# A change to a kernel

A Trainium2 kernel in raw Bass. Each change is traced through the code before it is run; then its result is given, and at the end why.

## The inputs

From the reference program:

~~~python
D_MODEL = 1024
BATCH = 1
SEQ = 1024
DEPTH = 2
DEC_BATCH = 8
DEC_SEQ = 1
PAST_LEN = 1024
PAGE_SIZE = 128
S5_WIDTH = D_MODEL // 2
S5_GROUP = 16
S5_GROUPS = S5_WIDTH // S5_GROUP
S5_STATE = 64
MLSTM_WIDTH = D_MODEL - S5_WIDTH
MLSTM_HEAD_DIM = 128
MLSTM_HEADS = MLSTM_WIDTH // MLSTM_HEAD_DIM
MLSTM_CHUNK = 64
ATT_HEAD_DIM = 128
ATT_HEADS = D_MODEL // ATT_HEAD_DIM
ATT_KV_HEADS = 2
ATT_GROUP = ATT_HEADS // ATT_KV_HEADS
ATT_WIDTH = ATT_HEADS * ATT_HEAD_DIM
IDX_HEADS = 8
IDX_DIM = 64
TOPK_MAX = 256
Q_BLOCK = 128
D_FF = 4 * D_MODEL
EPS = 1e-6
IN0_SIZES = (S5_WIDTH, MLSTM_WIDTH, MLSTM_WIDTH, MLSTM_WIDTH, MLSTM_WIDTH, MLSTM_HEADS, MLSTM_HEADS)
IN1_SIZES = (ATT_WIDTH, ATT_KV_HEADS * ATT_HEAD_DIM, ATT_KV_HEADS * ATT_HEAD_DIM, IDX_HEADS * IDX_DIM, IDX_DIM, IDX_HEADS)
IN0_WIDTH = sum(IN0_SIZES)
IN1_WIDTH = sum(IN1_SIZES)
kernel_name = "hybrid_s5_mlstm_dsa_decoder_step"
~~~

The reference program's inputs, by name, type and shape:

~~~text
x_prompt: float32 [1, 1024, 1024]
x_sample: float32 [8, 1, 1024]
state_s5_re: float32 [8, 32, 64]
state_s5_im: float32 [8, 32, 64]
state_mlstm_c: float32 [8, 4, 128, 128]
state_mlstm_n: float32 [8, 4, 128]
state_mlstm_m: float32 [8, 4]
cache_k: float32 [80, 128, 2, 128]
cache_v: float32 [80, 128, 2, 128]
cache_kidx: float32 [80, 128, 64]
page_table: int32 [8, 8]
norm_mix: float32 [2, 1024]
norm_mlp: float32 [2, 1024]
norm_final: float32 [1024]
w_in0: float32 [1024, 2568]
s5_lam_re: float32 [32, 64]
s5_lam_im: float32 [32, 64]
s5_log_dt: float32 [32]
s5_b_re: float32 [32, 64, 16]
s5_b_im: float32 [32, 64, 16]
s5_c_re: float32 [32, 16, 64]
s5_c_im: float32 [32, 16, 64]
s5_d: float32 [512]
w_glu: float32 [512, 512]
b_glu: float32 [512]
b_igate: float32 [4]
b_fgate: float32 [4]
w_out0: float32 [1024, 1024]
w_in1: float32 [1024, 2120]
w_out1: float32 [1024, 1024]
w_up: float32 [2, 1024, 4096]
w_down: float32 [2, 4096, 1024]
~~~

## The kernel

This version passes the check below. Parts that the changes do not touch are left out, as marked.

~~~python
import math
from contextlib import ExitStack
import concourse.bass as bass
import concourse.mybir as mybir
F32 = mybir.dt.float32
F32R = mybir.dt.float32r
I32 = mybir.dt.int32
ALU = mybir.AluOpType
ACT = mybir.ActivationFunctionType
AX_X = mybir.AxisListType.X
P = 128
D = 1024
KT = D // P
T = 1024
B = 8
N = T + B
CHUNKS = 3
CH = N // CHUNKS
TB = T // P
FF_GROUPS = 4
EPS = 1e-6
S5_W = 512
G = 32
GC = 16
GS = 64
SC = 8
NC = T // SC
YW = NC + 1 + B
UW = YW + B
BW = UW + 1
QUAD = 4
MH = 4
DH = 128
MC = 128
# ... lines 35 to 39 left out
IDIM = 64
# ... lines 41 to 48 left out
        self.sem = ctx.enter_context(nc.semaphore(name))
        self.stage = stage
        self.counts = []
    def at(self, n):
        return n + sum(count for stage, count in self.counts if stage < self.stage.now)
    def passed(self, n):
        self.counts.append((self.stage.now, n))
# ... lines 56 to 58 left out
class Tiles:
    pass
# ... lines 61 to 78 left out
class Machine:
    def __init__(self, ctx, nc, ins, outs):
        self.nc, self.ctx = nc, ctx
# ... lines 82 to 88 stand in the diff
        self.layer = 0
        self.resid = sb("resid", [P, KT, N])
        self.inv_rms = sb("inv_rms", [P, N])
# ... lines 92 to 102 left out
        self.s5_d, self.b_glu, self.g_final = self.vecs[:, 32:36], self.vecs[:, 36:40], self.vecs[:, 40:48]
# ... lines 104 to 106 left out
        self.ps = [self.ps_pair[b // 2][:, (b % 2) * 512:(b % 2) * 512 + 512] for b in range(8)]
        def signal(name):
            return Signal(ctx, nc, name, self.stage)
# ... lines 110 to 112 left out
        self.set_free = signal("set_free")
# ... lines 114 to 124 left out
        self.stored = signal("stored")
# ... lines 126 to 129 left out
        self.pe_a = signal("pe_a")
# ... lines 131 to 134 left out
        self.act_a = signal("act_a")
        self.act_b = signal("act_b")
        self.act_c = signal("act_c")
        self.act_d = signal("act_d")
# ... lines 139 to 150 left out
        self.dve_a = signal("dve_a")
        self.dve_b = signal("dve_b")
        self.dve_c = signal("dve_c")
        self.dve_d = signal("dve_d")
        self.dve_e = signal("dve_e")
# ... lines 156 to 166 left out
        self.ring_out = [signal("ring_out0"), signal("ring_out1")]
# ... lines 168 to 172 left out
        self.k_out = signal("k_out")
        self.mt_in = signal("mt_in")
        self.scanned = signal("scanned")
# ... lines 176 to 193 stand in the diff
    parts = []
    for stage in stages:
        m.stage.now += 1
        m.part = Part(m.stage.now)
        stage(m)
        m.part.tiles = m.placed()
        parts.append(m.part)
    m.part = None
    def run(engine, name):
        for part in parts:
            m.stage.now = part.number
            m.place(part.tiles)
            if name in part.programs:
                part.programs[name](engine)
    with m.nc.Block() as block:
        @block.sync
        def _(sp):
            run(sp, "sync")
        @block.gpsimd
        def _(pool):
            run(pool, "gpsimd")
        @block.tensor
        def _(pe):
            run(pe, "tensor")
        @block.scalar
        def _(act):
            run(act, "scalar")
        @block.vector
        def _(dve):
            run(dve, "vector")
def place_wide(m, name="proj", rows=20):
    m.proj = m.tile(m.right, name, [P, rows, N], side="right")
def place_in(m, layer):
# ... lines 227 to 230 left out
    if layer == 0:
        m.gates = m.tile(m.right, "gates", [36, 1, N], side="right")
# ... lines 233 to 235 left out
        place_wide(m, rows=IN1_ROWS)
# ... lines 237 to 240 left out
    m.last_hi = m.tile(m.left, "in_last_hi", [P, KT, m.last_width])
    m.last_lo = m.tile(m.left, "in_last_lo", [P, KT, m.last_width])
    if layer == 0:
        m.last_raw = m.tile(m.left, "in_last_raw", [P, KT, m.last_width])
        m.ring = [m.tile(m.left, f"in_ring{slot}_", [P, N]) for slot in range(2)]
        m.s5_work = m.tile(m.left, "s5_work", [P, 1, 16660])
        return
    m.last_raw = m.keys[:, 0, 2 * N:2 * N + KT * m.last_width].rearrange("p (k n) -> p k n", k=KT)
    m.sq = [m.keys[:, 0, N * i:N * i + N] for i in range(2)]
# ... lines 250 to 260 stand in the diff
    m.hidden = m.tile(m.left, "hidden", [P, KT, N])
def place_out(m):
    m.left.close()
# ... lines 264 to 267 left out
    m.x_hi = m.tile(m.left, "out_x_hi", [P, KT, N])
    m.x_lo = m.tile(m.left, "out_x_lo", [P, KT, N])
    m.relu = m.sq = [m.tile(m.left, f"relu_{slot}_", [P, N])[:] for slot in range(2)]
# ... lines 271 to 273 left out
def token_cols(n):
    return slice(n * CH, (n + 1) * CH)
def phase_load_x(m):
# ... lines 277 to 283 left out
    with nc.Block() as block:
# ... lines 285 to 304 left out
        def _(pe):
            pe.wait_ge(m.consts_set.sem, m.consts_set.at(1))
            for t in range(TB):
# ... lines 308 to 312 left out
                last.then_inc(m.pe_a.sem, 1)
# ... lines 314 to 319 left out
        def _(act):
# ... lines 321 to 328 left out
            act.wait_ge(m.dve_b.sem, m.dve_b.at(1))
# ... lines 330 to 335 left out
        def _(dve):
            V = nc.vector
            V.memset(m.inv_rms[:, 0:1], 0.0).then_inc(m.set_free.sem, 2)
            V.memset(m.inv_rms[:, 1:2], 0.0).then_inc(m.unit_done.sem, 2)
            V.memset(m.inv_rms[:, 2:3], 0.0).then_inc(m.w_split.sem, 2)
            V.memset(ssq, 1.0).then_inc(m.dve_b.sem, 1)
            for t in range(TB):
                dve.wait_ge(m.pe_a.sem, m.pe_a.at(t + 1))
# ... lines 344 to 380 left out
        last = m.nc.gpsimd.tensor_tensor(parts(lo[:, k]), x[:, k], hi[:, k], ALU.subtract)
# ... lines 382 to 388 left out
def unit_matmuls(pe, m, slot, j, x_hi, x_lo, ready=None):
# ... lines 390 to 395 left out
        last = product_parts(m.nc, banks, m.w_hi[:, slot, k, :], m.w_lo[:, slot, k, :], x_hi[:, k], x_lo[:, k],
                             k == 0, k == KT - 1)
# ... lines 398 to 405 left out
def low_tile(dve, m, x_hi, x_lo, gain, k, before=0):
# ... lines 407 to 409 left out
def square_tile(act, m, k, before=0):
# ... lines 411 to 413 left out
def add_square(dve, m, k, before=0):
# ... lines 415 to 429 left out
def last_tile_dve(dve, m, gain):
# ... lines 431 to 434 left out
        ins = m.nc.vector.tensor_scalar(m.inv_rms[:, token_cols(c)], m.ps[6 + c % 2][:, 0:CH], 1.0 / D, EPS, ALU.mult, ALU.add)
# ... lines 436 to 438 left out
    m.nc.vector.reciprocal(m.inv_rms[:], m.inv_rms[:]).then_inc(m.mean_set.sem, 1)
# ... lines 440 to 461 left out
def tile_final(eng, m, u):
    eng.wait_ge(m.set_free.sem, m.set_free.at(u + 3))
class Carver:
    def __init__(self, tile):
        self.flat = tile.rearrange("p a n -> p (a n)")
        self.at = 0
    def take(self, *shape, parts=P):
        n = math.prod(shape)
        ap = self.flat[0:parts, self.at:self.at + n]
        self.at += n
        assert self.at <= self.flat.shape[1], self.at
        names = "abcd"[:len(shape)]
        spec = " ".join(names)
        return ap if len(shape) == 1 else ap.rearrange(f"p ({spec}) -> p {spec}", **dict(zip(names[1:], shape[1:])))
def s5_tiles(m):
# ... lines 477 to 484 left out
    at = a.at
# ... lines 486 to 497 left out
    early = Carver(m.s5_work[:, :, at:])
    s.e = early.take(G, P)
    early = Carver(m.s5_work[:, :, at:])
# ... lines 501 to 503 left out
    early = Carver(m.s5_work[:, :, at_table:])
# ... lines 505 to 522 left out
def side_schedule():
    at = {}
# ... lines 525 to 532 left out
    for b, slot in enumerate(((11, 6), (12, 1), (12, 6), (13, 3), (15, 5), (16, 0), (16, 4), (17, 1))):
        put(*slot, "swap_in", b)
    for b, slot in enumerate(((12, 3), (13, 0), (13, 5), (14, 0), (16, 2), (16, 7), (17, 4), (17, 7))):
        put(*slot, "swap_out", b)
    for i, slot in enumerate(((14, 4), (14, 6), (15, 0), (15, 1), (15, 2), (17, 2), (17, 5), (17, 6), (18, 1), (18, 4),
                              (18, 6))):
        put(*slot, "y", i)
    put(19, 0, "fin", 0)
    put(3, 5, "c", 0)
    put(3, 7, "c", 1)
    order = [("lam", 0), ("s0", 0)]
# ... lines 544 to 549 stand in the diff
    w_out = m.ins["w_out0"].rearrange("(k p) n -> p k n", p=P)
    place_in(m, 0)
    s = s5_tiles(m)
    wg = m.last_raw[:]
    units = 20
    side_at, side_order, side_no = side_schedule()
    tri = triples()
    TWO_PI = 2 * math.pi
# ... lines 558 to 561 left out
    fin = s.spare[:, 0:3 * P]
# ... lines 563 to 567 left out
    def done(eng, *task):
        eng.wait_ge(m.side_done.sem, m.side_done.at(side_no[task] + 1))
# ... lines 570 to 573 left out
        eng.wait_ge(f.sem, f.at(n // 2 + 1))
    def both_freed(eng, *task):
        freed(eng, side_no[task])
# ... lines 577 to 583 stand in the diff
            nc.gpsimd.memset(s.u[:, :, NC:UW], 0.0).then_inc(m.u_clear.sem, 1)
            nc.gpsimd.memset(s.swap, 0.0)
            nc.gpsimd.memset(s.zeros, 0.0)
# ... lines 587 to 595 left out
            for u in range(1, units + 1):
                if u == 2:
                    pool.wait_ge(m.dma_d.sem, m.dma_d.at(32))
                    split(pool, m, wg, m.last_hi[:], m.last_lo[:]).then_inc(m.pool_a.sem, 1)
# ... lines 600 to 606 left out
        def _(sp):
            def load(u):
                load_unit(sp, m, u % 2, u // 2, w_in[:, :, u * P:u * P + P])
            def store(u):
                if u < 16:
                    sp.wait_ge(m.set_free.sem, m.set_free.at(u + 3))
# ... lines 613 to 615 left out
                sp.dma_start(dst, m.ring[u % 2][:]).then_inc(m.ring_out[u % 2].sem, 16)
            for half in (top, bot):
                sp.dma_start(s.lam_rows[:, 0, half], m.ins["s5_lam_re"]).then_inc(m.dma_a.sem, 16)
                sp.dma_start(s.lam_rows[:, 1, half], m.ins["s5_lam_im"]).then_inc(m.dma_a.sem, 16)
# ... lines 620 to 627 left out
            for part, name in enumerate(("re", "im")):
                for half in (top, bot):
                    sp.dma_start(s.b_in[half, part], m.ins["s5_b_" + name].rearrange("g s c -> s g c")
                                 ).then_inc(m.dma_e.sem, 16)
            sp.dma_start(m.spill, m.resid[:]).then_inc(m.x_stored.sem, 16)
# ... lines 633 to 636 left out
            load(2)
            load(3)
            for u in range(units):
# ... lines 640 to 645 stand in the diff
                sp.wait_ge(m.ring_out[slot].sem, m.ring_out[slot].at(16 * units // 2))
        @block.tensor
        def _(pe):
# ... lines 649 to 681 left out
            def k(half):
                begin("k", half)
                pe.wait_ge(m.e_set.sem, m.e_set.at(G // QUAD))
# ... lines 685 to 706 left out
            def y(i):
                begin("y", i)
                if i == 0:
                    pe.wait_ge(m.mt_in.sem, m.mt_in.at(16 * SC))
                    pe.wait_ge(m.s0_placed.sem, m.s0_placed.at(1))
                pe.wait_ge(m.turned_back.sem, m.turned_back.at((tri[i][1] - 1) // QUAD + 1))
# ... lines 713 to 717 left out
            def final(_):
                begin("fin", 0)
                pe.wait_ge(m.turned_back.sem, m.turned_back.at(G // QUAD))
# ... lines 721 to 745 left out
            pe.wait_ge(m.set_free.sem, m.set_free.at(units + 1))
# ... lines 747 to 749 left out
            last.then_inc(m.pe_a.sem, 1)
        @block.scalar
        def _(act):
# ... lines 753 to 757 left out
            nc.scalar.activation(s.dt, s.dt, ACT.Exp).then_inc(m.act_a.sem, 1)
            act.wait_ge(m.dve_b.sem, m.dve_b.at(1))
            nc.scalar.activation(s.tmp[:, 0, :], s.tmp[:, 0, :], ACT.Exp).then_inc(m.act_b.sem, 1)
# ... lines 761 to 763 left out
            y_channel = m.y_dram.rearrange("(g c) n -> c g n", c=GC)
            def load_u():
                act.wait_ge(m.ring_out[0].sem, m.ring_out[0].at(32))
                act.wait_ge(m.ring_out[1].sem, m.ring_out[1].at(32))
                act.wait_ge(m.u_clear.sem, m.u_clear.at(1))
                for step in range(SC):
                    rows = slice(P - GC * step - GC, P - GC * step)
                    act.dma_start(s.u[rows, :, 0:NC], by_channel[:, :, NC * step:NC * step + NC]).then_inc(m.u_in.sem, 16)
                act.dma_start(s.u[P - GC:P, :, NC + 1:YW], by_channel[:, :, T:N]).then_inc(m.u_in.sem, 16)
                act.dma_start(s.u[0:GC, :, YW:UW], by_channel[:, :, T:N]).then_inc(m.u_in.sem, 16)
# ... lines 774 to 776 left out
            def k(half):
                done(act, "k", half)
                nc.scalar.copy(s.kall[:, half * (G // 2):(half + 1) * (G // 2)].rearrange("p g c -> p (g c)"),
                               bank("k", half)[:, 0:G // 2 * GC]).then_inc(free("k", half), 1)
# ... lines 781 to 787 left out
            def m1(i):
# ... lines 789 to 792 left out
                if g1 == G:
                    act.wait_ge(m.k_out.sem, m.k_out.at(16 * (SC + 1)))
                    for j in range(SC):
                        act.dma_start(s.mt[GC * j:GC * j + GC], m.k_dram[:, :, GC * j:GC * j + P]).then_inc(m.mt_in.sem, 16)
            def y(i):
                done(act, "y", i)
                g0, g1 = tri[i]
                nc.scalar.copy(s.u[:, g0:g1, 0:YW], bank("y", i)[:, 0:YW * (g1 - g0)].rearrange("p (g n) -> p g n", n=YW)
                               ).then_inc(free("y", i), 1)
                for half in range(2):
                    g = slice(half * (G // 2), (half + 1) * (G // 2))
                    if g0 < g.stop <= g1:
# ... lines 805 to 812 stand in the diff
                nc.scalar.copy(fin[0:G, 0:P], out[0:G, 0:P])
                nc.scalar.copy(fin[:, P:3 * P], out[:, P:3 * P]).then_inc(m.fin_set.sem, 1)
# ... lines 815 to 824 stand in the diff
            kinds = {"et": et, "k": k, "m1": m1, "y": y, "fin": final}
            load_u()
            for u in range(2, units):
                for step in range(KT):
# ... lines 829 to 838 stand in the diff
            V.tensor_scalar(root, ssq, 1.0 / D, EPS, ALU.mult, ALU.add)
            V.drain()
            V.reciprocal(root, root).then_inc(m.mean_set.sem, 1)
# ... lines 842 to 848 left out
            V.tensor_copy(m.inv_rms[:, 0:512], m.ps[6][:])
            V.tensor_copy(m.inv_rms[:, 512:T], m.ps[7][:]).then_inc(m.evac_a.sem, 1)
            dve.wait_ge(m.mean_part.sem, m.mean_part.at(2))
            V.tensor_copy(m.inv_rms[:, T:N], m.ps[6][:, 0:B]).then_inc(m.evac_a.sem, 1)
            V.drain()
            def evac(u):
                dve.wait_ge(m.unit_done.sem, m.unit_done.at(u + 1))
                if u >= 2:
                    dve.wait_ge(m.ring_out[u % 2].sem, m.ring_out[u % 2].at(16 * (u // 2)))
                out = m.ring[u % 2]
                for c in range(CHUNKS):
                    src, r, dst = m.ps[3 * (u % 2) + c][:, 0:CH], m.inv_rms[:, token_cols(c)], out[:, token_cols(c)]
                    if u < 4:
                        w = CH // SC if c < 2 else NC - 2 * (CH // SC)
                        c0 = c * (CH // SC)
                        if c == 2:
                            V.tensor_tensor(out[:, T:N], src[:, SC * w:CH], r[:, SC * w:CH], ALU.mult)
                        dst = out[:, 0:T].rearrange("p (s c) -> p c s", s=SC)[:, c0:c0 + w, :]
                        src, r = (t[:, 0:SC * w].rearrange("p (c s) -> p c s", s=SC) for t in (src, r))
                    last = V.tensor_tensor(dst, src, r, ALU.mult)
                last.then_inc(m.set_free.sem, 1)
# ... lines 870 to 881 left out
            def angles():
# ... lines 883 to 885 left out
                dve.wait_ge(m.act_a.sem, m.act_a.at(1))
                V.tensor_tensor(s.tmp[:, 0, :], s.lam[:, 0, :], s.dt, ALU.mult).then_inc(m.dve_b.sem, 1)
# ... lines 888 to 903 left out
            def powers():
                dve.wait_ge(m.act_b.sem, m.act_b.at(1))
# ... lines 906 to 963 left out
            def samples():
                done(dve, "s0", 0)
                rows = bank("s0", 0).rearrange("p (t b g) -> p t b g", t=2, b=B)
# ... lines 967 to 1008 left out
            def c_first():
                done(dve, "c", 0)
                done(dve, "c", 1)
                rows = [bank("c", part).rearrange("p (g c) -> p g c", g=G) for part in range(2)]
# ... lines 1013 to 1018 left out
            def c_quad(i):
                rows = [bank("c", part).rearrange("p (g c) -> p g c", g=G)[:, quad(i)] for part in range(2)]
# ... lines 1021 to 1074 left out
            def rotate_back(b):
# ... lines 1076 to 1082 left out
                V.tensor_tensor(x, x, t, ALU.add).then_inc(m.turned_back.sem, 1)
# ... lines 1084 to 1127 left out
            evac(14)
            table_level(1, 6)
            rotate(4)
            evac(15)
            rotate(5)
            rotate_back(4)
            rotate(6)
            rotate_back(5)
            evac(16)
# ... lines 1137 to 1149 stand in the diff
    m.dma_b.passed(64)
    m.dma_c.passed(48)
# ... lines 1152 to 1163 stand in the diff
    for slot, q in enumerate(m.side_free):
        q.passed(len([n for n in range(len(side_order) - 1) if n % 2 == slot]))
    for q in m.ring_out:
        q.passed(16 * units // 2)
# ... lines 1168 to 1173 left out
    units_passed(m, units)
def ml_tiles(m):
    s = m.ml = Tiles()
    a = Carver(m.ml_rows[:])
# ... lines 1178 to 1183 left out
    s.m0 = a.take(B, parts=MH)
    s.m_s = a.take(B, parts=MH)
    s.rows_s = a.take(3, B, parts=MH)
# ... lines 1187 to 1193 stand in the diff
    s.probs = [c.take(MH, MC) for _ in range(2)]
    s.q_part = [c.take(MH, MC) for _ in range(2)]
    s.h_tok = [c.take(MH, DH) for _ in range(2)]
# ... lines 1197 to 1199 left out
    s.pack = m.s5_small[:, 0, 0:T]
    x = Carver(m.s5_small[:])
# ... lines 1202 to 1213 left out
    s.tail = x.take(16, B)
    return s
def phase_ml_front(m):
# ... lines 1217 to 1238 stand in the diff
            with nc.allow_non_contiguous_dma("32 bytes a row"):
                sp.dma_start(s.tail, m.ml_dram[:, :, T:N]).then_inc(m.stored.sem, 16)
            sp.wait_ge(m.dve_d.sem, m.dve_d.at(1))
            with nc.allow_non_contiguous_dma("36 values"):
                sp.dma_start(m.outs["p_m"].rearrange("b h -> h b"), s.mx[:, T - 1:T]).then_inc(m.stored.sem, 16)
                sp.dma_start(m.outs["s_m"].rearrange("b h -> h b"), s.m_s).then_inc(m.stored.sem, 16)
# ... lines 1245 to 1250 stand in the diff
            pool.drain()
            nc.gpsimd.memset(s.mask[:, 0:T:MC], 0.0)
            nc.gpsimd.affine_select(out=s.sel, in_=s.sel, compare_op=ALU.not_equal, fill=1.0, base=0,
# ... lines 1254 to 1282 stand in the diff
                    last = nc.scalar.activation(gated[:, o, token_cols(c)], m.ps[3 * (o % 2) + c][:, 0:CH], ACT.Sigmoid,
                                                bias=m.b_glu[:, o:o + 1], scale=0.5)
                last.then_inc(m.act_d.sem, 1)
# ... lines 1286 to 1290 left out
            nc.scalar.activation(s.pack[96:100], s.mx[:, 0:T], ACT.Exp, scale=-1.0)
            nc.scalar.activation(s.decay_row, s.decay_row, ACT.Exp)
            nc.scalar.activation(s.rows_s, s.rows_s, ACT.Exp).then_inc(m.act_c.sem, 1)
            gate(2)
            gate(3)
# ... lines 1296 to 1339 stand in the diff
            V.tensor_tensor_scan(s.mx[:, 0:T], s.lf[:, 0:T], s.ig[:, 0:T], 0.0, ALU.add, ALU.max)
            V.tensor_tensor(s.tmp[:, 0:B], s.lf[:, T:N], s.m0, ALU.add)
            dve.drain()
            V.tensor_tensor(s.m_s, s.tmp[:, 0:B], s.ig[:, T:N], ALU.max)
            V.memset(s.m_prev[:, 0:1], 0.0)
            V.tensor_copy(s.m_prev[:, 1:], s.mx[:, MC - 1:T - 1:MC])
            V.tensor_tensor(s.gap, s.b[:, MC - 1:T:MC], s.mx[:, MC - 1:T:MC], ALU.subtract)
# ... lines 1347 to 1370 left out
        @block.tensor
        def _(pe):
# ... lines 1373 to 1384 stand in the diff
                pe.wait_ge(m.act_d.sem, m.act_d.at(o - 1))
                for k in range(4):
                    rows(o, k)
            pe.wait_ge(m.act_c.sem, m.act_c.at(3))
            for c in range(NMC):
                nc.tensor.matmul(m.ps[6][:, 16 * c:16 * c + 16], s.pack[:, c * MC:(c + 1) * MC], quarter, start=True, stop=True)
            for h in range(MH):
# ... lines 1392 to 1394 left out
                at = 2 * MH * NMC + 3 * B * h
                last = nc.tensor.matmul(m.ps[7][:, at:at + 3 * B], s.sel[:, h],
# ... lines 1397 to 1407 stand in the diff
    for q in (m.pool_a, m.pool_b, m.dve_d, m.pe_b):
        q.passed(1)
def phase_ml_chunks(m):
    nc = m.nc
    s = m.ml
    scale = DH ** -0.5
    ps_a, ps_s, ps_v, ps_k = m.ps[0], m.ps[1], m.ps[2], m.ps[3]
    W = DH + 1
# ... lines 1416 to 1419 left out
    loads = m.stage_in
# ... lines 1421 to 1425 left out
    with nc.Block() as block:
        @block.sync
        def _(sp):
            def stage(c):
                sp.dma_start(s.stage[c % 4], m.ml_dram[:, :, c * MC:(c + 1) * MC]).then_inc(loads[c % 4].sem, 16)
# ... lines 1431 to 1435 left out
            sp.dma_start(m.outs["s_n"].rearrange("b h k -> (b h) k"), s.n_rows[0:B * MH, 1]).then_inc(m.stored.sem, 16)
            for c in range(NMC):
                sp.wait_ge(m.dve_d.sem, m.dve_d.at(c + 1))
                sp.dma_start(m.outs["s_c"][c].rearrange("h k v -> k h v"), s.c_smp[c]).then_inc(m.state_out.sem, 16)
                if c + 4 < NMC:
                    sp.wait_ge(m.dve_e.sem, m.dve_e.at(c + 1))
                    stage(c + 4)
            sp.wait_ge(m.dve_b.sem, m.dve_b.at(NMC))
            sp.dma_start(m.outs["p_c"].rearrange("b h k v -> k (b h) v"), s.c_state[NMC % 2][:, :, 0:DH]
                         ).then_inc(m.stored.sem, 16)
            sp.wait_ge(m.act_e.sem, m.act_e.at(2))
            sp.dma_start(m.outs["p_n"].rearrange("b h k -> (b h) k"), s.n_rows[0:MH, 0]).then_inc(m.stored.sem, 16)
            sp.wait_ge(m.state_out.sem, m.state_out.at(16 * B))
            sp.wait_ge(m.stored.sem, m.stored.at(48))
        @block.tensor
        def _(pe):
            def inputs(c):
                load = loads[c % 4]
                x = s.stage[c % 4]
                pe.wait_ge(load.sem, load.at(16 * (c // 4 + 1)))
                if c >= 1:
                    pe.wait_ge(m.act_d.sem, m.act_d.at(c))
                for h in range(MH):
                    last = nc.tensor.matmul(heads(ps_a)[:, h], s.sel[:, h], s.a[:, c * MC:(c + 1) * MC], start=True, stop=True)
                last.then_inc(m.pe_a.sem, 1)
                if c >= 1:
                    pe.wait_ge(m.dve_a.sem, m.dve_a.at(c))
# ... lines 1463 to 1467 left out
                if c >= 3:
                    pe.wait_ge(m.dve_e.sem, m.dve_e.at(c - 2))
# ... lines 1470 to 1500 left out
            def gains(c):
                pe.wait_ge(m.act_b.sem, m.act_b.at(c + 1))
                pe.wait_ge(m.act_c.sem, m.act_c.at(c + 1))
                if c >= 1:
                    pe.wait_ge(m.dve_b.sem, m.dve_b.at(c))
# ... lines 1506 to 1509 left out
            def numbers(c):
                pe.wait_ge(m.dve_a.sem, m.dve_a.at(c + 1))
# ... lines 1512 to 1514 left out
                if c >= 1:
                    pe.wait_ge(m.pool_b.sem, m.pool_b.at(c))
                    pe.wait_ge(m.dve_b.sem, m.dve_b.at(c))
# ... lines 1518 to 1676 left out
    for load in loads:
# ... lines 1678 to 1755 left out
        last = nc.vector.tensor_tensor(x, m.ps[3 * slot + c][:, 0:CH], x, ALU.add)
    last.then_inc(m.set_free.sem, 1)
def phase_mlp(m, layer):
# ... lines 1759 to 1763 left out
    units = FF_GROUPS * per_group
# ... lines 1765 to 1885 left out
def phase_final(m):
# ... lines 1887 to 1893 left out
    early = 3
    def rows(t):
# ... lines 1896 to 1967 left out
Q_UNITS, KV_UNITS, QI_UNITS = 8, 4, 4
def score_width(i):
    return P * (i + 1)
def l1_tiles(m):
# ... lines 1972 to 1976 left out
    at = 2 * N + KT * (IDIM + IH)
    late = Carver(m.keys[:, :, 0:at])
    early = Carver(m.keys[:, :, at:])
# ... lines 1980 to 1995 left out
    s.after = x.take(TB)
# ... lines 1997 to 2004 left out
    s.before = x.take(B, PAGES, parts=SB)
# ... lines 2006 to 2022 left out
def phase_in1(m):
    nc = m.nc
    w_in = m.ins["w_in1"].rearrange("(k p) n -> p k n", p=P)
    units = QI_UNITS
# ... lines 2027 to 2090 left out
def phase_rows(m):
# ... lines 2092 to 2095 left out
    W = IDIM + IH
    half = TB // 2
    with nc.Block() as block:
# ... lines 2099 to 2107 left out
        def _(dve):
# ... lines 2109 to 2112 left out
            for i in range(2):
                dve.wait_ge(m.pe_a.sem, m.pe_a.at(i + 1))
                rows = m.ps[i][:, 0:half * W].rearrange("p (t w) -> p t w", w=W)
# ... lines 2116 to 2152 left out
def phase_index(m):
# ... lines 2154 to 2163 left out
    with nc.Block() as block:
# ... lines 2165 to 2172 left out
        def _(pe):
            def prompt(n):
# ... lines 2175 to 2177 left out
                half, w = h % 2, score_width(i)
                rows = slice(IDIM * half, IDIM * half + IDIM)
# ... lines 2180 to 2302 left out
def phase_topk(m):
# ... lines 2304 to 2331 left out
    units = Q_UNITS + KV_UNITS
# ... lines 2333 to 2345 left out
        at = 3 * (u % 2) if u < Q_UNITS else 0
# ... lines 2347 to 2352 left out
    with nc.Block() as block:
        @block.sync
        def _(sp):
            def load(u):
# ... lines 2357 to 2392 left out
        def _(pe):
# ... lines 2394 to 2424 left out
            def rows(t):
# ... lines 2426 to 2658 left out
def phase_attend(m):
    nc = m.nc
    s = m.l1
    scale = DH ** -0.5
# ... lines 2663 to 2688 left out
    with nc.Block() as block:
# ... lines 2690 to 2705 left out
        def _(pe):
# ... lines 2707 to 2720 left out
            def turn_probs(n):
# ... lines 2722 to 2726 left out
                half = dve_blocks(i)
# ... lines 2728 to 2780 left out
        def _(dve):
            V = nc.vector
            def mask(n):
# ... lines 2784 to 2792 left out
                V.tensor_scalar(st[:, a + 1:a + 2], st[:, a:a + 1], -scale, None, ALU.mult).then_inc(m.dve_a.sem, 1)
            def copy_t(n):
                i, h = heads[n]
                half = dve_blocks(i)
# ... lines 2797 to 2801 left out
                ins.then_inc(m.dve_b.sem, 1)
# ... lines 2803 to 2820 left out
            def sample_part(n):
# ... lines 2822 to 2828 left out
                if n == add_at:
                    dve.wait_ge(m.act_d.sem, m.act_d.at(1))
# ... lines 2831 to 2856 left out
        def _(act):
            def exps(n):
# ... lines 2859 to 2861 left out
                act.wait_ge(m.dve_a.sem, m.dve_a.at(n + 1))
                nc.scalar.activation(masked[n % 2][:, 0:w], masked[n % 2][:, 0:w], ACT.Exp, bias=st[:, a + 1:a + 2],
                                     scale=scale, accum_out=st[:, a + 2:a + 3]).then_inc(m.act_a.sem, 1)
            def copy_t(n):
                i, h = heads[n]
                half = dve_blocks(i)
# ... lines 2868 to 2870 left out
                nc.scalar.copy(probs_t[n % 2][:, half:i + 1].rearrange("p a n -> p (a n)"), by_act[:, 0:(i + 1 - half) * P]
                               ).then_inc(m.act_b.sem, 1)
            def out(n):
                i, h = heads[n]
                act.wait_ge(m.pe_d.sem, m.pe_d.at(n + 1))
                nc.scalar.copy(m.normed[:, h, i * P:(i + 1) * P], ps_ot[:, 0:P]).then_inc(m.act_c.sem, 1)
            exps(0)
            exps(1)
            for n in range(n_heads + 2):
# ... lines 2880 to 2885 left out
                if n == exp_at:
                    act.wait_ge(m.dve_d.sem, m.dve_d.at(3))
                    nc.scalar.activation(flat4, flat4, ACT.Exp, scale=scale)
                    nc.scalar.activation(flat3(s.new_p), flat3(s.new_p), ACT.Exp, scale=scale).then_inc(m.act_d.sem, 1)
    for q in (m.pe_a, m.pe_b, m.pe_c, m.pe_d, m.act_a, m.act_b, m.act_c, m.dve_a, m.dve_b, m.dve_c):
# ... lines 2891 to 2893 left out
    m.act_d.passed(1)
    for q in m.page_in:
        q.passed(16 * PAGES)
# ... lines 2897 to 2903 stand in the diff
def program(nc, ins, outs):
    with ExitStack() as ctx:
        m = Machine(ctx, nc, ins, outs)
        m.spill = nc.dram_tensor("resid_spill", [P, KT, N], F32).ap()
        m.s5_dram = nc.dram_tensor("s5_by_channel", [S5_W, N], F32).ap()
        m.y_dram = nc.dram_tensor("s5_outputs", [S5_W, N], F32).ap()
        m.ml_dram = nc.dram_tensor("ml_inputs", [P, 16, N], F32).ap()
        m.q_dram = nc.dram_tensor("query_rows", [P, AH, N], F32).ap()
        m.k_dram = nc.dram_tensor("s5_kernels", [GC, G, (2 * SC - 1) * GC], F32).ap()
        for phase in PHASES:
# ... lines 2914 to 2932 left out
    arrays, ins, outs = {}, {}, {}
# ... lines 2934 to 2936 left out
        ins[name] = nc.dram_tensor(f"in_{name}", a.shape, _mybir.dt.from_np(a.dtype), kind="ExternalInput").ap()
# ... lines 2938 to 2942 left out
~~~

## The check

Each version is built for the chip and then run in the instruction-level simulator with its race detector on. The run must end, and the outputs must be finite and agree with the reference within bounds. A version can fail by a data race, a semaphore race, a deadlock, NaN or inf, wrong values, a read of memory that it has not written, or a refusal by the build. The simulator fills memory that was never written with NaN and refuses most reads of bytes that still belong to an earlier tile. The race detector takes semaphore waits and drains, with what follows from them, as order. Queue order serves between TensorE's matmuls and transposes, except in the row-tile case below; on another engine it does not order a compute instruction's write after an earlier compute instruction's read, whatever the distance. It also counts as data races, when nothing orders them, two engines on one PSUM bank and 32-partition quadrant, reads included; two matmuls from different row tiles of one tiling mode into one bank and quadrant; and two Pool instructions in which different Q7 cores both read or both write the same 16 partitions, the cores being counted from each operand's start partition. A wait on an engine's compute instruction covers its earlier compute instructions. Most reads of SBUF or PSUM bytes last written under another tensor's name are refused, padding included.

## Change 1, to the kernel above

~~~diff
--- before.py
+++ after.py
@@ -82,7 +82,7 @@
         self.ins, self.outs = ins, outs
         self.stage = Stage()
         self.part = None
-        self.place((None,) * 12)
+        self.place((None,) * 13)
         def sb(name, shape, dt=F32):
             return ctx.enter_context(nc.sbuf_tensor(name, shape, dt))
         self.left, self.mixed, self.ahead, self.right = ExitStack(), ExitStack(), ExitStack(), ExitStack()
@@ -176,18 +176,27 @@
         self.turned_back = signal("turned_back")
         self.s0_placed = signal("s0_placed")
         self.o_gated = signal("o_gated")
-        self.y_out = signal("y_out")
+        self.y_out = [signal(f"y_out{half}") for half in range(2)]
         self.fin_set = signal("fin_set")
         self.gained = signal("gained")
+        self.glu_in = [signal(f"glu_in{k}") for k in range(4)]
+        self.glu_w_in = signal("glu_w_in")
+        self.gates_in = signal("gates_in")
+        self.states_out = signal("states_out")
+        self.skipped = signal("skipped")
+        self.squared = signal("squared")
+        self.cubed = signal("cubed")
+        self.tanh_done = signal("tanh_done")
+        self.gelu_done = signal("gelu_done")
         self.page_in = [signal(f"page_in{b}") for b in range(B)]
     def block(self):
         return self.part if self.part else self.nc.Block()
     def placed(self):
         return (self.x_hi, self.x_lo, self.h_hi, self.h_lo, self.next_hi, self.next_lo, self.relu, self.sq,
-                self.last_hi, self.last_lo, self.last_raw, self.proj)
+                self.last_hi, self.last_lo, self.last_raw, self.proj, self.ring)
     def place(self, tiles):
         (self.x_hi, self.x_lo, self.h_hi, self.h_lo, self.next_hi, self.next_lo, self.relu, self.sq,
-         self.last_hi, self.last_lo, self.last_raw, self.proj) = tiles
+         self.last_hi, self.last_lo, self.last_raw, self.proj, self.ring) = tiles
     def tile(self, stack, name, shape, side="left"):
         return stack.enter_context(self.nc.sbuf_tensor(f"{name}{self.layer}", shape, F32, side=side))
 def joined(m, *stages):
@@ -250,11 +259,21 @@
 def place_mixer(m):
     m.left.close()
     m.normed = m.tile(m.mixed, "normed", [P, KT, N])
-    m.hidden = m.tile(m.left, "hidden", [P, KT, N])
-    m.wts = m.tile(m.left, "wts", [P, 2, KT, P])
-    m.ml_rows = m.tile(m.left, "ml_rows", [P, 1, 7900])
     m.ml_ahead = m.tile(m.left, "ml_ahead", [P, 1, 2 * 16 * MC])
-    m.s5_small = m.tile(m.left, "s5_small", [P, 1, 2720])
+    m.s5_small = m.tile(m.left, "s5_small", [P, 1, KT * N - 2 * 16 * MC])
+    m.ml_rows = m.tile(m.left, "ml_rows", [P, 1, 7928])
+    m.ml_work = m.tile(m.left, "ml_work", [P, 1, 10488])
+    g = m.glu = Tiles()
+    c = Carver(m.ml_work[:])
+    late = c.take(4, N)
+    c.take(184)
+    early = c.take(4, N)
+    g.y = [early[:, 0], early[:, 1], late[:, 0], late[:, 1]]
+    g.u = [early[:, 2], early[:, 3], late[:, 2], late[:, 3]]
+    g.w = c.take(4, 4 * P)
+    x = Carver(m.resid[:])
+    g.inner = x.take(4, N)
+    g.gated = x.take(4, N)
 def place_attend(m):
     m.ahead.close()
     m.normed = m.tile(m.mixed, "normed", [P, KT, N])
@@ -544,6 +563,29 @@
     for slot in sorted(at):
         order += at[slot]
     return at, order, {task: n for n, task in enumerate(order)}
+GELU_CUBIC = 0.044715
+def gelu_load(sp, m, k):
+    sp.dma_start(m.glu.y[k], m.y_dram[k * P:(k + 1) * P]).then_inc(m.glu_in[k].sem, 16)
+    sp.dma_start(m.glu.u[k], m.s5_dram[k * P:(k + 1) * P]).then_inc(m.glu_in[k].sem, 16)
+def gelu_square(act, m, k):
+    act.wait_ge(m.skipped.sem, m.skipped.at(k + 1))
+    m.nc.scalar.activation(m.glu.inner[:, k], m.glu.y[k], ACT.Square).then_inc(m.squared.sem, 1)
+def gelu_tanh(act, m, k):
+    act.wait_ge(m.cubed.sem, m.cubed.at(k + 1))
+    m.nc.scalar.activation(m.glu.inner[:, k], m.glu.inner[:, k], ACT.Tanh, scale=GELU_CUBIC * math.sqrt(2 / math.pi)
+                           ).then_inc(m.tanh_done.sem, 1)
+def gelu_skip(dve, m, k):
+    y = m.glu.y[k]
+    dve.wait_ge(m.glu_in[k].sem, m.glu_in[k].at(32))
+    m.nc.vector.scalar_tensor_tensor(y, m.glu.u[k], m.s5_d[:, k:k + 1], y, ALU.mult, ALU.add).then_inc(m.skipped.sem, 1)
+def gelu_cube(dve, m, k):
+    inner = m.glu.inner[:, k]
+    dve.wait_ge(m.squared.sem, m.squared.at(k + 1))
+    m.nc.vector.scalar_tensor_tensor(inner, inner, 1.0 / GELU_CUBIC, m.glu.y[k], ALU.add, ALU.mult).then_inc(m.cubed.sem, 1)
+def gelu_end(dve, m, k):
+    dve.wait_ge(m.tanh_done.sem, m.tanh_done.at(k + 1))
+    m.nc.vector.scalar_tensor_tensor(m.glu.y[k], m.glu.inner[:, k], 1.0, m.glu.y[k], ALU.add, ALU.mult
+                                     ).then_inc(m.gelu_done.sem, 1)
 def phase_in0(m):
     nc = m.nc
     w_in = m.ins["w_in0"].rearrange("(k p) n -> p k n", p=P)
@@ -577,7 +619,7 @@
         freed(eng, side_no[task] - 1)
     def quad(b):
         return slice(QUAD * b, QUAD * b + QUAD)
-    with nc.Block() as block:
+    with m.block() as block:
         @block.gpsimd
         def _(pool):
             nc.gpsimd.memset(wg, 0.0).then_inc(m.pool_a.sem, 1)
@@ -640,6 +682,17 @@
                 store(u)
                 if u + 4 < units:
                     load(u + 4)
+                if u == 17:
+                    sp.wait_ge(m.y_out[0].sem, m.y_out[0].at(16 * (SC + 1)))
+                    sp.wait_ge(m.turned_back.sem, m.turned_back.at(G // QUAD))
+                    gelu_load(sp, m, 0)
+                    gelu_load(sp, m, 1)
+                if u == 18:
+                    sp.wait_ge(m.y_out[1].sem, m.y_out[1].at(16 * (SC + 1)))
+                    done(sp, "fin", 0)
+                    gelu_load(sp, m, 2)
+                    gelu_load(sp, m, 3)
+                    sp.dma_start(m.glu.w, m.ins["w_glu"].rearrange("(k p) n -> p k n", p=P)).then_inc(m.glu_w_in.sem, 16)
             for slot in range(2):
                 load_unit(sp, m, slot, units // 2, w_out[:, :, slot * P:slot * P + P])
             for slot in range(2):
@@ -805,8 +858,8 @@
                         both_freed(act, "y", i)
                         for step in range(SC):
                             act.dma_start(y_channel[:, g, NC * step:NC * step + NC], s.u[GC * step:GC * step + GC, g, 0:NC]
-                                          ).then_inc(m.y_out.sem, 16)
-                        act.dma_start(y_channel[:, g, T:N], s.u[0:GC, g, NC + 1:YW]).then_inc(m.y_out.sem, 16)
+                                          ).then_inc(m.y_out[half].sem, 16)
+                        act.dma_start(y_channel[:, g, T:N], s.u[0:GC, g, NC + 1:YW]).then_inc(m.y_out[half].sem, 16)
             def final(_):
                 done(act, "fin", 0)
                 out = bank("fin", 0)
@@ -815,10 +868,10 @@
                 act.wait_ge(m.fin_set.sem, m.fin_set.at(1))
                 for part, name in enumerate(("re", "im")):
                     act.dma_start(m.outs["p_s5_" + name].rearrange("b g s -> (b g) s"), fin[0:G, GS * part:GS * part + GS]
-                                  ).then_inc(m.stored.sem, 16)
+                                  ).then_inc(m.states_out.sem, 16)
                     act.dma_start(m.outs["s_s5_" + name].rearrange("(a b) g s -> (b g) a s", a=2),
                                   fin[:, P:3 * P].rearrange("p (a n) -> p a n", a=2)[:, :, GS * part:GS * part + GS]
-                                  ).then_inc(m.stored.sem, 16)
+                                  ).then_inc(m.states_out.sem, 16)
             def gate(u):
                 act.wait_ge(m.set_free.sem, m.set_free.at(u + 3))
                 nc.scalar.activation(m.ring[u % 2][:], m.ring[u % 2][:], ACT.Sigmoid).then_inc(m.o_gated.sem, 1)
@@ -829,10 +882,21 @@
                     for kind, i in side_at.get((u, step), ()):
                         if kind in kinds:
                             kinds[kind](i)
+                if u == 19:
+                    for k in range(2):
+                        gelu_tanh(act, m, k)
+                    for k in range(2, 4):
+                        gelu_square(act, m, k)
                 if u >= 16:
                     gate(u)
-            act.wait_ge(m.y_out.sem, m.y_out.at(16 * 2 * (SC + 1)))
-            act.wait_ge(m.stored.sem, m.stored.at(64))
+                if u == 18:
+                    for k in range(2):
+                        gelu_square(act, m, k)
+            for k in range(2, 4):
+                gelu_tanh(act, m, k)
+            for half in range(2):
+                act.wait_ge(m.y_out[half].sem, m.y_out[half].at(16 * (SC + 1)))
+            act.wait_ge(m.states_out.sem, m.states_out.at(64))
         @block.vector
         def _(dve):
             V = nc.vector
@@ -1137,13 +1201,34 @@
             rotate(7)
             rotate_back(6)
             rotate_back(7)
-            for u in range(17, units):
-                evac(u)
+            evac(17)
+            for k in range(2):
+                gelu_skip(dve, m, k)
+            evac(18)
+            for k in range(2):
+                gelu_cube(dve, m, k)
+            for k in range(2):
+                gelu_end(dve, m, k)
+            for k in range(2, 4):
+                gelu_skip(dve, m, k)
+            evac(19)
+            for k in range(2, 4):
+                gelu_cube(dve, m, k)
+            for k in range(2, 4):
+                gelu_end(dve, m, k)
             dve.wait_ge(m.pe_a.sem, m.pe_a.at(1))
             for c in range(CHUNKS):
                 for rows in (slice(0, 4), slice(32, 36)):
-                    V.tensor_tensor(m.gates[rows, 0, token_cols(c)], m.ps[c][rows, 0:CH], m.inv_rms[rows, token_cols(c)], ALU.mult)
+                    last = V.tensor_tensor(m.gates[rows, 0, token_cols(c)], m.ps[c][rows, 0:CH], m.inv_rms[rows, token_cols(c)],
+                                           ALU.mult)
+            last.then_inc(m.gates_in.sem, 1)
     m.pool_a.passed(2)
+    for q in (m.skipped, m.squared, m.cubed, m.tanh_done, m.gelu_done):
+        q.passed(4)
+    for q in m.glu_in:
+        q.passed(32)
+    m.glu_w_in.passed(16)
+    m.gates_in.passed(1)
     for q in (m.pe_a, m.pool_b, m.u_clear, m.s0_placed, m.act_a, m.act_b, m.act_c, m.dve_b, m.dve_c, m.fin_set):
         q.passed(1)
     m.dma_a.passed(80)
@@ -1152,12 +1237,13 @@
     m.dma_d.passed(32)
     m.dma_e.passed(64)
     m.x_stored.passed(16)
-    m.stored.passed(64)
+    m.states_out.passed(64)
     m.o_gated.passed(4)
     m.u_in.passed(16 * 10)
     m.k_out.passed(16 * (SC + 1))
     m.mt_in.passed(16 * SC)
-    m.y_out.passed(16 * 2 * (SC + 1))
+    for q in m.y_out:
+        q.passed(16 * (SC + 1))
     for q in (m.e_set, m.scanned, m.turned_back):
         q.passed(G // QUAD)
     m.side_done.passed(len(side_order))
@@ -1187,7 +1273,7 @@
     c, e = Carver(m.resid[:]), Carver(m.ml_ahead[:])
     s.stage = [t.take(16, MC) for t in (e, e, c, c)]
     s.c_smp = [c.take(MH, DH) for _ in range(B)]
-    c = Carver(m.hidden[:])
+    c = Carver(m.ml_work[:])
     s.c_state = [c.take(MH, DH + 1) for _ in range(2)]
     s.v_ext = [c.take(MH, DH + 1) for _ in range(2)]
     s.k_tok = [c.take(MH, DH) for _ in range(2)]
@@ -1217,22 +1303,12 @@
     nc = m.nc
     place_mixer(m)
     s = ml_tiles(m)
-    w_glu = m.wts[:].rearrange("p a b c -> p (a b c)").rearrange("p (k n) -> p k n", k=4)
-    y = m.normed[:, 4:8, :]
-    u = m.hidden[:, 0:4, :]
-    x = Carver(m.resid[:])
-    inner = x.take(4, N)
-    gated = x.take(4, N)
-    loads = (m.dma_c, m.dma_d, m.dma_e, m.dma_f)
-    cubic = 0.044715
+    w_glu, y, gated = m.glu.w, m.glu.y, m.glu.gated
     quarter = m.ident[:].rearrange("p (q x) -> p q x", x=32)[:, :, 0:MH]
-    with nc.Block() as block:
+    with m.block() as block:
         @block.sync
         def _(sp):
-            for k in range(4):
-                sp.dma_start(y[:, k], m.y_dram[k * P:(k + 1) * P]).then_inc(loads[k].sem, 16)
-                sp.dma_start(u[:, k], m.s5_dram[k * P:(k + 1) * P]).then_inc(loads[k].sem, 16)
-            sp.dma_start(w_glu, m.ins["w_glu"].rearrange("(k p) n -> p k n", p=P)).then_inc(m.dma_b.sem, 16)
+            sp.wait_ge(m.pe_a.sem, m.pe_a.at(0))
             for c in range(2):
                 sp.dma_start(s.stage[c], m.ml_dram[:, :, c * MC:(c + 1) * MC]).then_inc(m.stage_in[c].sem, 16)
             sp.dma_start(s.n_rows[0:B * MH, 0], m.ins["state_mlstm_n"].rearrange("b h k -> (b h) k")).then_inc(m.norms_in.sem, 16)
@@ -1245,6 +1321,11 @@
             sp.wait_ge(m.stored.sem, m.stored.at(48))
         @block.gpsimd
         def _(pool):
+            pool.wait_ge(m.pe_a.sem, m.pe_a.at(0))
+            for half in range(2):
+                pool.wait_ge(m.y_out[half].sem, m.y_out[half].at(0))
+            for slot in range(2):
+                pool.wait_ge(m.ring_out[slot].sem, m.ring_out[slot].at(0))
             nc.gpsimd.memset(s.sel, 0.0)
             nc.gpsimd.memset(s.pack, 0.0).then_inc(m.pool_b.sem, 1)
             nc.gpsimd.memset(s.mask[:, 0:T], 1.0)
@@ -1254,29 +1335,19 @@
                                     pattern=[[-1, MH], [0, P]], channel_multiplier=1).then_inc(m.pool_a.sem, 1)
         @block.scalar
         def _(act):
+            act.wait_ge(m.pe_a.sem, m.pe_a.at(0))
+            for half in range(2):
+                act.wait_ge(m.y_out[half].sem, m.y_out[half].at(0))
+            for slot in range(2):
+                act.wait_ge(m.ring_out[slot].sem, m.ring_out[slot].at(0))
             act.dma_start(s.bias[:, 0:1], m.ins["b_igate"].rearrange("(h a) -> h a", a=1)).then_inc(m.dma_a.sem, 16)
             act.dma_start(s.bias[:, 1:2], m.ins["b_fgate"].rearrange("(h a) -> h a", a=1)).then_inc(m.dma_a.sem, 16)
             with nc.allow_non_contiguous_dma("32 values"):
                 act.dma_start(s.m0, m.ins["state_mlstm_m"].rearrange("b h -> h b")).then_inc(m.dma_a.sem, 16)
-            def square(k):
-                act.wait_ge(m.dve_a.sem, m.dve_a.at(k + 1))
-                nc.scalar.activation(inner[:, k], y[:, k], ACT.Square).then_inc(m.act_a.sem, 1)
-            def tanh(k):
-                act.wait_ge(m.dve_b.sem, m.dve_b.at(k + 1))
-                nc.scalar.activation(inner[:, k], inner[:, k], ACT.Tanh, scale=cubic * math.sqrt(2 / math.pi)
-                                     ).then_inc(m.act_b.sem, 1)
-            square(0)
-            square(1)
             act.wait_ge(m.dve_c.sem, m.dve_c.at(1))
             nc.scalar.activation(s.tmp, s.tmp, ACT.Exp, scale=-1.0).then_inc(m.act_c.sem, 1)
             act.wait_ge(m.dve_c.sem, m.dve_c.at(2))
             nc.scalar.activation(s.tmp, s.tmp, ACT.Ln).then_inc(m.act_c.sem, 1)
-            tanh(0)
-            square(2)
-            tanh(1)
-            square(3)
-            tanh(2)
-            tanh(3)
             def gate(o):
                 act.wait_ge(m.pe_a.sem, m.pe_a.at(o + 1))
                 for c in range(CHUNKS):
@@ -1296,44 +1367,28 @@
         @block.vector
         def _(dve):
             V = nc.vector
-            def skip(k):
-                dve.wait_ge(loads[k].sem, loads[k].at(32))
-                V.scalar_tensor_tensor(y[:, k], u[:, k], m.s5_d[:, k:k + 1], y[:, k], ALU.mult, ALU.add).then_inc(m.dve_a.sem, 1)
-            def cube(k):
-                dve.wait_ge(m.act_a.sem, m.act_a.at(k + 1))
-                V.scalar_tensor_tensor(inner[:, k], inner[:, k], 1.0 / cubic, y[:, k], ALU.add, ALU.mult).then_inc(m.dve_b.sem, 1)
-            def gelu(k):
-                dve.wait_ge(m.act_b.sem, m.act_b.at(k + 1))
-                V.scalar_tensor_tensor(y[:, k], inner[:, k], 1.0, y[:, k], ALU.add, ALU.mult).then_inc(m.dve_e.sem, 1)
             def gate_out(k):
                 dve.wait_ge(m.act_d.sem, m.act_d.at(k + 1))
                 V.scalar_tensor_tensor(m.normed[:, k, 0:T].rearrange("p (c s) -> p s c", s=SC),
                                        gated[:, k, 0:T].rearrange("p (s c) -> p s c", s=SC), 0.5,
-                                       y[:, k, 0:T].rearrange("p (s c) -> p s c", s=SC), ALU.mult, ALU.mult)
-                V.scalar_tensor_tensor(m.normed[:, k, T:N], gated[:, k, T:N], 0.5, y[:, k, T:N], ALU.mult, ALU.mult)
-            skip(0)
-            skip(1)
+                                       y[k][:, 0:T].rearrange("p (s c) -> p s c", s=SC), ALU.mult, ALU.mult)
+                V.scalar_tensor_tensor(m.normed[:, k, T:N], gated[:, k, T:N], 0.5, y[k][:, T:N], ALU.mult, ALU.mult)
+            for half in range(2):
+                dve.wait_ge(m.y_out[half].sem, m.y_out[half].at(0))
+            for slot in range(2):
+                dve.wait_ge(m.ring_out[slot].sem, m.ring_out[slot].at(0))
             dve.wait_ge(m.dma_a.sem, m.dma_a.at(48))
+            dve.drain()
             V.tensor_scalar(s.ig, m.gates[0:4, 0], s.bias[:, 0:1], None, ALU.add)
             V.tensor_copy(s.b, m.gates[32:36, 0])
             dve.drain()
             V.tensor_scalar(s.lf, s.b, s.bias[:, 1:2], None, ALU.add)
             dve.drain()
             V.scalar_tensor_tensor(s.tmp, s.lf, -1.0, s.lf, ALU.mult, ALU.max).then_inc(m.dve_c.sem, 1)
-            cube(0)
             dve.wait_ge(m.act_c.sem, m.act_c.at(1))
             V.tensor_scalar(s.tmp, s.tmp, 1.0, None, ALU.add).then_inc(m.dve_c.sem, 1)
-            skip(2)
-            cube(1)
-            gelu(0)
-            skip(3)
-            cube(2)
-            gelu(1)
-            cube(3)
-            gelu(2)
             dve.wait_ge(m.act_c.sem, m.act_c.at(2))
             V.scalar_tensor_tensor(s.lf, s.lf, 0.0, s.tmp, ALU.min, ALU.subtract)
-            gelu(3)
             dve.drain()
             dve.wait_ge(m.pool_a.sem, m.pool_a.at(1))
             V.tensor_tensor_scan(s.b[:, 0:T], s.mask[:, 0:T], s.lf[:, 0:T], 0.0, ALU.mult, ALU.add)
@@ -1373,12 +1428,15 @@
             def rows(o, k):
                 for c in range(CHUNKS):
                     last = nc.tensor.matmul(m.ps[3 * (o % 2) + c][:, 0:CH], w_glu[:, k, o * P:(o + 1) * P],
-                                            y[:, k, token_cols(c)], start=(k == 0), stop=(k == 3))
+                                            y[k][:, token_cols(c)], start=(k == 0), stop=(k == 3))
                 if k == 3:
                     last.then_inc(m.pe_a.sem, 1)
-            pe.wait_ge(m.dma_b.sem, m.dma_b.at(16))
+            pe.wait_ge(m.glu_w_in.sem, m.glu_w_in.at(0))
+            pe.wait_ge(m.set_free.sem, m.set_free.at(2))
+            pe.wait_ge(m.gates_in.sem, m.gates_in.at(0))
             for k in range(4):
-                pe.wait_ge(m.dve_e.sem, m.dve_e.at(k + 1))
+                if k == 0:
+                    pe.wait_ge(m.gelu_done.sem, m.gelu_done.at(0))
                 for o in range(2):
                     rows(o, k)
             for o in range(2, 4):
@@ -1397,11 +1455,8 @@
                                         s.rows_s.rearrange("p q b -> p (q b)"), start=True, stop=True)
             last.then_inc(m.pe_b.sem, 1)
     m.dma_a.passed(48)
-    m.dma_b.passed(16)
     m.stored.passed(48)
-    for load in loads:
-        load.passed(32)
-    for q in (m.dve_a, m.dve_b, m.dve_e, m.act_a, m.act_b, m.act_d, m.pe_a):
+    for q in (m.act_d, m.pe_a):
         q.passed(4)
     for q in (m.dve_c, m.act_c):
         q.passed(3)
@@ -2897,7 +2952,7 @@
     m.dma_a.passed(16)
     m.dma_b.passed(16)
     m.stored.passed(6 * 16)
-PHASES = [phase_load_x, phase_in0, phase_ml_front, phase_ml_chunks,
+PHASES = [phase_load_x, lambda m: joined(m, phase_in0, phase_ml_front), phase_ml_chunks,
           lambda m: joined(m, lambda m: phase_out(m, "w_out0", 0), lambda m: phase_mlp(m, 0), phase_in1),
           phase_rows, phase_index, phase_topk, phase_attend,
           lambda m: joined(m, lambda m: phase_out(m, "w_out1", 1), lambda m: phase_mlp(m, 1), phase_final)]
~~~

### Trace

1. The hunks in order.
- `place`/`placed`: 13 entries; `ring` joins the saved tiles.
- Signals: `y_out` becomes two; `glu_in[4]`, `glu_w_in`, `gates_in`, `states_out` and five gelu signals are new.
- `place_mixer`: `hidden` and `wts` go; `ml_work` [P,1,10488] comes; `s5_small` grows to 4160, `ml_rows` to 7928. `m.glu` carves y, u and w from `ml_work`, `inner` and `gated` from `resid`.
- Gelu helpers for SP, ACT and DVE.
- `phase_in0`: uses `m.block()`; loads after stores 17 and 18; split y signals; states on `states_out`; gelu interleaved on ACT and DVE; `gates_in`.
- `passed` counts change. `ml_tiles` carves from `ml_work`.
- `phase_ml_front`: loads and gelu removed, entry waits added.
- PHASES: the two phases are joined.

2. Placement. The new left tiles, in floats: `normed` 0..8256, `ml_ahead` ..12352, `s5_small` ..16512, `ml_rows` ..24440, `ml_work` ..34928. The placement of in0's `x_hi`/`x_lo` is left out. If they fill 0..16512 and `last_width` is 36, then `last_*` take 864, `ring` 2064, and `s5_work` spans 19440..36100. `ml_work` then begins at `s5_work` offset 5000, and 864+2064+5000 is exactly the 7928 of `ml_rows`. The new top, 34928, lies under 36100, so no space problem appears.

3. Carver sums: 4128 + 184 + 4128 + 2048 = 10488, exactly `ml_work`. `resid` 8256 holds two 4128 blocks. `ml_tiles`' pieces previously fitted `hidden` (8256), so the larger tile serves.

4. Are tiles resolved properly when programs run later? Both phases are constructed first, so `m.glu` exists. `m.ring` is read while programs run, and `m.place(part.tiles)` restores it. `s`, `wg` and `fin` are closed over. The old tuple would have lost nothing here, and the new one is consistent at 13.

5. Do the early loads hit live S5 data? `gelu_load(0)` and `(1)` follow `y_out[0]` at 144 and `turned_back` at 8; `(2)`, `(3)` and `w` follow `y_out[1]` at 144 and `done(sp, "fin", 0)`. The second set is behind every y copy, every y store and all PE side work. The first set overlaps y tasks for the second half, so its bytes (offsets 9312..13440 by step 2) must hold only the first half of `u` and rotation data. The `s5_tiles` lines are left out. The same holds for `s.spare`: its DMAs are awaited only by ACT on `states_out`, so it must lie outside `ml_work` and `ml_rows`, which leaves the last 1172 floats. Neither can be decided from printed lines; the odd 184 gap fits a deliberate boundary.

6. DRAM order. Half 0 of y is groups 0..15, 256 channels, rows of k=0 and 1. Nine DMAs at 16 give 144, the awaited count. The `s5_dram` rows come from stores 0..3; ACT waits both `ring_out` at 32 before `load_u`, and its y stores follow, so SP's `y_out` wait carries that order. Each `glu_in[k]` gets two DMAs and is awaited at the full 32.

7. Does `resid` still feed the spill when `gelu_square(0)` writes `inner`? The spill DMA increments `x_stored`; its wait is not printed. Lines 633-636 stand directly after it on SP, and any SP wait there precedes `gelu_load`, hence `skipped` and the square. Unseen, so it stays a risk.

8. Deadlock walk.
- DVE: rotate_back(7), evac(17), skip 0,1. SP reaches the loads after store(17), which needs evac(17) and gate(17); ACT does gate(17) after its unit-17 tasks, including y at (17,2). No wait points back to skip.
- DVE evac(18) needs PE unit 18 and store(16). ACT u=18: y tasks, gate(18), square 0,1. DVE cube 0,1, then end 0,1, which needs tanh 0,1.
- ACT u=19: the fin task at step 0 needs PE unit 19, whose banks 3-5 need evac(17), already past. Then tanh 0,1 after cube 0,1.
- Square 2,3 needs skip 2,3, after end 1 and SP's second loads. SP needs store(18) (gate 18), the (18,6) y stores and fin, all earlier on ACT or PE.
- gate(19) needs evac(19), directly after skip 3. Then cube 2,3 needs square 2,3; ACT leaves the loop and does tanh 2,3; end 2,3 follow. SP store(19) needs gate(19). PE's gate matmuls await `set_free.at(21)`, evac(18).
No cycle.

9. In-place hazards on DVE and ACT. Skip(k) writes y[k]; square waits `skipped`; cube waits `squared`, so DVE's second read of y[k] is ordered through ACT. Tanh waits `cubed`, and end waits `tanh_done`, which orders end's write of y[k] after cube's read. Columns for different k are disjoint. All operands are SBUF from partition 0, and `s5_d` is [P,1].

10. Stage-2 entry. `at(0)` sums the `passed` of all earlier stages, the first part's included. `pe_a` at(0) follows evac(18), hence `rotate_back(7)`, and PE's last reads of x and last tiles. SP has already waited both `y_out` and finally both `ring_out`. Pool and ACT wait `pe_a`, `y_out` and `ring_out` before writing `ml_rows`; store(18), store(19) follow gates 18, 19, so ring reads are covered. DVE waited `pe_a.at(1)` in stage 1 and waits the rest. SP's reload from `ml_dram` follows its own `ring_out` waits.

11. PSUM. PE's glu matmuls use banks 0-5. `set_free.at(2)` in stage 2 means twenty evacs plus the seed 2; that assumes the hidden units_passed counts 20 here, as `at(u+3)` suggests. `gates_in` covers DVE's last reads of banks 0-2. Banks 6 and 7 are written after `act_c.at(3)`, behind ACT's fin copy and behind DVE's `dve_c(3)`, so their old readers are finished.

12. PE inputs: `gelu_done.at(0)` totals four ends, so all y[k] are ready at k=0; `glu_w_in.at(0)` is 16. Both were written under `ml_work`. `gated` is written by ACT before `gate_out` waits `act_d`.

13. Removed blocks. DVE's gates read now follows `dve.drain()`. `s.tmp` passes DVE, ACT, DVE, ACT, DVE with `dve_c`/`act_c`. `dve_a`, `dve_b`, `dve_e`, `act_a`, `act_b`, `dma_b` and dma_c..f lose both increments and `passed` in ml_front. `stored` loses 64 in both places; `states_out` gains 64 in both. The remaining 48 matches three 16s.

14. Forecast. No printed line yields a fault. The riskiest new access is the k=0,1 load into live `s5_work` bytes, guarded by `y_out[0]` and `turned_back.at(G // QUAD)`; the exact fit of the sizes suggests a computed layout. If it fails, a data race on `s5_work` or `resid` is likeliest. A pass is expected.

Verdict before the run: it passes the check (chance of passing: 77 in 100).

### Result

The version passed the check. It also gave the right result on a Trainium2 chip.

## Why change 1 passed

A near version failed with a semaphore race:

~~~text
SemaphoreRace: Activation (I-2738) increments semaphore 174:y_out from 144 to 160 and is not ordered after SP (I-353)'s wait for it >= 144, which can be met by Activation (I-2715) (incremented it to 16), Activation (I-2716) (incremented it to 32), Activation (I-2717) (incremented it to 48), Activation (I-2718) (incremented it to 64), Activation (I-2719) (incremented it to 80), Activation (I-2720) (incremented it to 96), Activation (I-2721) (incremented it to 112), Activation (I-2722) (incremented it to 128), Activation (I-2723) (incremented it to 144) and also by Activation (I-2716) (incremented it to 32), Activation (I-2717) (incremented it to 48), Activation (I-2718) (incremented it to 64) [cut]
~~~

From that version to this one (the hunks that bear on the fault; 7 others are left out):

~~~diff
--- before.py
+++ after.py
@@ -177,5 +177,5 @@
         self.s0_placed = signal("s0_placed")
         self.o_gated = signal("o_gated")
-        self.y_out = signal("y_out")
+        self.y_out = [signal(f"y_out{half}") for half in range(2)]
         self.fin_set = signal("fin_set")
         self.gained = signal("gained")
@@ -683,10 +684,10 @@
                     load(u + 4)
                 if u == 17:
-                    sp.wait_ge(m.y_out.sem, m.y_out.at(16 * (SC + 1)))
+                    sp.wait_ge(m.y_out[0].sem, m.y_out[0].at(16 * (SC + 1)))
                     sp.wait_ge(m.turned_back.sem, m.turned_back.at(G // QUAD))
                     gelu_load(sp, m, 0)
                     gelu_load(sp, m, 1)
                 if u == 18:
-                    sp.wait_ge(m.y_out.sem, m.y_out.at(16 * 2 * (SC + 1)))
+                    sp.wait_ge(m.y_out[1].sem, m.y_out[1].at(16 * (SC + 1)))
                     done(sp, "fin", 0)
                     gelu_load(sp, m, 2)
@@ -858,6 +859,6 @@
                         for step in range(SC):
                             act.dma_start(y_channel[:, g, NC * step:NC * step + NC], s.u[GC * step:GC * step + GC, g, 0:NC]
-                                          ).then_inc(m.y_out.sem, 16)
-                        act.dma_start(y_channel[:, g, T:N], s.u[0:GC, g, NC + 1:YW]).then_inc(m.y_out.sem, 16)
+                                          ).then_inc(m.y_out[half].sem, 16)
+                        act.dma_start(y_channel[:, g, T:N], s.u[0:GC, g, NC + 1:YW]).then_inc(m.y_out[half].sem, 16)
             def final(_):
                 done(act, "fin", 0)
~~~

The riskiest point is SP's early read of `y_dram` inside `phase_in0`, after store 17. ACT issues nine stores per half (SC + 1 = 9), 16 each, so 144 means half 0 has landed only if every other store that raises the same semaphore is ordered after the wait or after those nine increments.

The near version used one `m.y_out` for both halves. Its message shows this. I-2715 to I-2723 raise it to 144. I-2738, likely the first store of half 1, raises it from 144 to 160 without being ordered after SP's I-353 wait for >= 144. ACT waits there neither for SP nor for the half-0 stores to complete, so half-1 increments can fill the count while a half-0 store is unfinished. `gelu_load(sp, m, 0)` could then read old rows.

`.then_inc(m.y_out[half].sem, 16)` with `sp.wait_ge(m.y_out[0].sem, ...)` closes it: only nine stores feed each semaphore, and each wait asks for all nine. The message supplies the checker's rule; the Trainium skill's page "DMA: Bandwidth & Descriptors" says the same of DMAs in flight that share a semaphore.

`states_out` removes a similar sharing: ACT would wait for 64 on `stored`, which SP raises in the joined `phase_ml_front`. The cut message shows no race there; that part is not run.

The trace in hindsight. The forecast was right. Step 6 came nearest: it counted "Nine DMAs at 16 give 144" and so found the wait full. It did not say why two semaphores are needed, and step 13 treated `states_out` as bookkeeping only. The real risk was thus closed by count, not by naming the sharing.

Steps 2, 5, 7 and 11 rested on left-out lines: the in0 layout, `s5_tiles`, the wait on `x_stored`, and `units_passed`. The simulator pass settles these doubts for the checker: no race or stale read came from the early loads, from `inner` over `resid`, or from the PE entry waits. The deadlock walk in step 8 is borne out as well.

To carry over. When a change adds a wait for part of the DMAs on a semaphore, check that every later DMA on that semaphore is ordered after the wait or after the increments that the wait counts; a matching count is not enough. Check the same for a semaphore shared by two phases that are being joined.
